# A change to a kernel

A Trainium2 kernel in Tile. Each change is traced through the code before it is run; then its result is given, and at the end why.

## The inputs

From the reference program:

~~~python
D_MODEL = 1024
BATCH = 1
SEQ = 1024
DEPTH = 2
GRID_W = 64
CTX_LEN = 256
N_HEADS = 4
HEAD_DIM = 64
V_DIM = 2 * HEAD_DIM
QK_WIDTH = N_HEADS * 2 * HEAD_DIM
ATTN_WIDTH = N_HEADS * V_DIM
SSM_WIDTH = D_MODEL // 4
SSM_P = 16
SSM_G = SSM_WIDTH // SSM_P
SSM_N = 64
FNET_WIDTH = D_MODEL // 4
FNET_G = 4
FNET_C = FNET_WIDTH // FNET_G
MIX_WIDTH = ATTN_WIDTH + SSM_WIDTH + FNET_WIDTH
IN_WIDTH = 2 * QK_WIDTH + ATTN_WIDTH + SSM_WIDTH + FNET_WIDTH
D_FF = 4 * D_MODEL
Q_BLOCK = 128
ROPE_BASE = 10000.0
EPS = 1e-6
kernel_name = 'hybrid_diffattn_s5_fnet_dit_block'
~~~

The reference program's inputs, by name, type and shape:

~~~text
x: float32 [1, 1024, 1024]
c: float32 [1, 1024]
ctx: float32 [1, 256, 1024]
c_ctx: float32 [1024]
w_mod: float32 [2, 1024, 6144]
b_mod: float32 [2, 6144]
g_norm1: float32 [2, 1024]
w_in: float32 [2, 1024, 2048]
g_qnorm: float32 [2, 64]
g_knorm: float32 [2, 64]
lam_q1: float32 [2, 64]
lam_k1: float32 [2, 64]
lam_q2: float32 [2, 64]
lam_k2: float32 [2, 64]
g_subln: float32 [2, 128]
ssm_a_re: float32 [2, 2, 16, 64]
ssm_a_im: float32 [2, 2, 16, 64]
ssm_log_dt: float32 [2, 2, 16]
ssm_b_re: float32 [2, 2, 16, 64, 16]
ssm_b_im: float32 [2, 2, 16, 64, 16]
ssm_c_re: float32 [2, 2, 16, 16, 64]
ssm_c_im: float32 [2, 2, 16, 16, 64]
ssm_d: float32 [2, 256]
w_glu: float32 [2, 256, 256]
b_glu: float32 [2, 256]
w_fnet: float32 [2, 4, 64, 64]
w_out: float32 [2, 1024, 1024]
g_norm2: float32 [2, 1024]
w_ff1: float32 [2, 1024, 4096]
w_ff2: float32 [2, 4096, 1024]
~~~

## The kernel

This version passes the check below. Parts that the changes do not touch are left out, as marked.

~~~python
import math
from itertools import chain
from contextlib import ExitStack, contextmanager, nullcontext
import numpy as np
import concourse.bacc as bacc
import concourse.bass as bass
import concourse.tile as tile
from concourse import mybir
from concourse.bass_utils import run_bass_kernel_spmd
from concourse.masks import make_identity
F32 = mybir.dt.float32
F32R = mybir.dt.float32r
BF16 = mybir.dt.bfloat16
I32 = mybir.dt.int32
AF = mybir.ActivationFunctionType
ALU = mybir.AluOpType
AX = mybir.AxisListType
DEPTH = 2
D = 1024
SEQ = 1024
CTX = 256
TOK = SEQ + CTX
NH = 4
DH = 64
SG = 16
SN = 64
SP = 16
NCH = TOK // 8
FF = 4096
EPS = 1e-6
KD = D // 128
GROUPS = ((0, 512), (512, 512), (1024, 256))
_INS = ('x', 'c', 'ctx', 'c_ctx', 'w_mod', 'b_mod', 'g_norm1', 'w_in', 'g_qnorm', 'g_knorm',
# ... lines 34 to 39 left out
    row = (t // 64).astype(np.float32)[..., None]
# ... lines 41 to 58 left out
class Block:
    def __init__(self, ctx, tc, io, out):
        self.tc, self.nc, self.io, self.out = tc, tc.nc, io, out
        self.pools = {}
        self.n = 0
        self.smtag = 'sm'
        ctx.enter_context(self.scope(cst=1, psm=1, s5=16, kv=4, w4=8, r2=3, t2=4))
        self.pools['pd'] = ctx.enter_context(tc.tile_pool(name='pd', bufs=1, space=bass.MemoryType.DRAM))
    @contextmanager
    def scope(self, psum=None, **bufs):
        old = dict(self.pools)
        with ExitStack() as ctx:
            for n, b in bufs.items():
                self.pools[n] = ctx.enter_context(self.tc.tile_pool(name=self.nm(n + '_'), bufs=b, reuse_waits='tile'))
            for n, b in (psum or {}).items():
                self.pools[n] = ctx.enter_context(self.tc.tile_pool(
                    name=self.nm(n + '_'), bufs=b, space=bass.MemoryType.PSUM, reuse_waits='tile'))
            yield
        self.pools = old
    def dense(self, f, **bufs):
        return self.scope(psum={'b': 8 - f, 'f': f}, **bufs)
    def nm(self, s):
        self.n += 1
        return f'{s}{self.n}'
    def tl(self, pool, shape, dt=F32):
        return self.pools[pool].tile(list(shape), dt, tag=pool, name=self.nm(pool + '_t'))
    def s5(self, shape, dt=F32):
        return self.tl('s5', shape, dt)
    def w4(self, shape, dt=F32):
        return self.tl('w4', shape, dt)
    def r2(self, shape=(128, 512), dt=F32):
        return self.tl('r2', shape, dt)
    def t2(self, shape=(128, 512), dt=F32):
        return self.tl('t2', shape, dt)
    def bg(self, shape, dt=F32):
        return self.tl('bg', shape, dt)
    def pb(self, shape=(128, 512)):
        return self.tl('b', shape)
    def pf(self, shape=(128, 512)):
        return self.tl('f' if 'f' in self.pools else 'b', shape)
    def psmall(self, shape, tag, bufs, dt=F32):
        return self.pools['psm'].tile(list(shape), dt, tag=tag, name=self.nm(tag), bufs=bufs)
    def sm(self, cols, dt=F32):
        return self.psmall([128, 32], self.smtag, 5, dt)[:, 0:cols]
    def c1(self, shape, name, dt=F32):
        return self.pools['cst'].tile(list(shape), dt, tag=name, name=self.nm(name))
    def dram(self, shape, name):
        return self.pools['pd'].tile(list(shape), F32, tag=name, name=name)
    def rsqrt(self, x, y, n):
        self.nc.gpsimd.tensor_tensor(y, x, self.mhalf[:, 0:n], ALU.pow)
    def exp_exact(self, out, x, n):
        v = self.nc.vector
        k, r, p = (self.sm(n) for _ in range(3))
        e = self.sm(n, I32)
        v.tensor_scalar(r, x, -87.0, 88.7, ALU.max, ALU.min)
        v.tensor_scalar(k, r, 1.4426950408889634, 12582912.0, ALU.mult, ALU.add)
        v.tensor_scalar(k, k, -12582912.0, None, ALU.add)
# ... lines 116 to 122 left out
    def cmul(self, eng, o, a, b, t):
        eng.tensor_tensor(t[0], a[0], b[0], ALU.mult)
        eng.tensor_tensor(t[1], a[1], b[1], ALU.mult)
        eng.tensor_tensor(t[2], a[0], b[1], ALU.mult)
        eng.tensor_tensor(t[3], a[1], b[0], ALU.mult)
        eng.tensor_tensor(o[0], t[0], t[1], ALU.subtract)
        eng.tensor_tensor(o[1], t[2], t[3], ALU.add)
    def split(self, raw, h, l, eng=None):
        self.nc.scalar.copy(h, raw)
        (eng or self.nc.vector).tensor_tensor(l, raw, h, ALU.subtract)
    def load_raw(self):
        nc, io = self.nc, self.io
        dma = nc.sync.dma_start
        scr = self.bg((128, 11, 32))
        ab = self.bg((32, 2, 128))
        rows = self.bg((128, 128))
        bm = self.bg((96, 128))
        small = []
        for j, n in enumerate(('ssm_a_re', 'ssm_a_im')):
            for l in range(2):
                small.append((ab[l * 16:l * 16 + 16, j].rearrange('g (d n) -> g d n', d=2), io[n][l].rearrange('d g n -> g d n')))
        for l in range(2):
            for d in range(2):
                small.append((scr[d * 64:d * 64 + 64, 2, l * 16:l * 16 + 16], io['ssm_log_dt'][l, d:d + 1].to_broadcast([64, 16])))
        small.append((rows[0:8], io['c'].rearrange('o (k p) -> (o k) p', p=128)))
        small.append((rows[8:16], io['c_ctx'].rearrange('(k p) -> k p', p=128)))
        o = 16
        for n, m in (('g_norm1', 16), ('g_norm2', 16), ('b_glu', 4)):
            small.append((rows[o:o + m], io[n].rearrange('l (k p) -> (l k) p', p=128)))
            o += m
        small.append((rows[52:54], io['g_subln']))
        small.append((bm, io['b_mod'].rearrange('l (k p) -> (l k) p', p=128)))
        xv = io['x'].rearrange('o (c i) d -> (o c) i d', i=8)
        cv = io['ctx'].rearrange('o (c i) d -> (o c) i d', i=8)
        raw = []
        for t in range(10):
# ... lines 159 to 165 left out
            for a, b in small[t * 2:t * 2 + 2]:
                dma(a, b)
        return raw, rows, bm, scr, ab
    def setup(self, rows, bm):
        nc, io = self.nc, self.io
        self.idn = self.c1([128, 128], 'idn')
# ... lines 172 to 176 left out
        th = self.bg((16, 128))
        nc.scalar.activation(th, rows[0:16], AF.Tanh, scale=0.5)
        nc.vector.scalar_tensor_tensor(rows[0:16], th, 1.0, rows[0:16], ALU.add, ALU.mult)
        p = self.pb((128, 54))
        nc.tensor.transpose(p, rows[0:54], self.idn[0:54, 0:54])
        self.vc = self.c1([128, 54], 'vc')
        nc.vector.tensor_copy(self.vc, p)
# ... lines 184 to 189 left out
        self.gsub = self.c1([128, 2], 'gsub')
        p = self.pb((128, 96))
        nc.tensor.transpose(p, bm, self.idn[0:96, 0:96])
        self.bmod = self.c1([128, 2, 48], 'bmod')
        nc.vector.tensor_copy(self.bmod, p.rearrange('p (l k) -> p l k', l=2))
        self.mod = [self.c1([128, 48, 2], f'mod{l}') for l in range(DEPTH)]
        self.am = [[self.c1([128, KD, 2], f'am{l}{j}') for j in range(2)] for l in range(DEPTH)]
        self.XD = self.dram([KD, 128, TOK], 'XD')
        self.MD = self.dram([KD, 128, TOK], 'MD')
        self.QD = self.dram([10, 2, 128, 512], 'QD')
        self.KD = self.dram([NH, 2, 128, TOK], 'KD')
        self.UF = self.dram([TOK, 512], 'UF')
        self.HD = self.dram([SG, SP, 8, NCH], 'HD')
        self.PD = [self.dram([8, 128, 2, 4, 128], f'PD{l}') for l in range(DEPTH)]
# ... lines 204 to 208 left out
    def lambdas(self):
        nc, io = self.nc, self.io
        lam = self.bg((128, 4, 2, 64))
        for j, n in enumerate(('lam_q1', 'lam_k1', 'lam_q2', 'lam_k2')):
            nc.sync.dma_start(lam[:, j].rearrange('p l d -> p (l d)'),
                              io[n].rearrange('(o l) d -> o (l d)', o=1).to_broadcast([128, 128]))
        pr = self.bg((128, 2, 2, 64))
        for j in range(2):
            nc.vector.tensor_tensor(pr[:, j], lam[:, 2 * j], lam[:, 2 * j + 1], ALU.mult)
        s = self.sm(4)
        nc.vector.reduce_sum(s.rearrange('p (j l) -> p j l', j=2), pr, axis=AX.X)
        e = self.sm(4)
        self.exp_exact(e, s, 4)
        self.nlam = self.c1([128, 2], 'nlam')
# ... lines 223 to 227 left out
    def xtiles(self):
        t = [self.tl('kv', [128, 2, TOK]) for _ in range(4)]
        return [t[k // 2][:, k % 2] for k in range(KD)]
    def load_x(self, raws):
        nc, io = self.nc, self.io
        X = self.xtiles()
        ssq = self.c1([128, 10], 'ssq0')
        rb = []
        for g, (s, w) in enumerate(GROUPS):
            nt = w // 128
            raw = raws[g * 4:g * 4 + nt]
            for t, r in enumerate(raw):
                jk = self.tl('qk', [128, D], BF16)
                nc.scalar.activation(jk, r, AF.Square, accum_out=ssq[:, g * 4 + t:g * 4 + t + 1])
            for k in range(KD):
                p = self.pb()
                for t in range(nt):
                    nc.tensor.transpose(p[:, t * 128:(t + 1) * 128], raw[t][:, k * 128:(k + 1) * 128], self.idn)
                if k % 2:
                    nc.vector.tensor_copy(X[k][:, s:s + w], p[:, :w])
                else:
                    nc.scalar.copy(X[k][:, s:s + w], p[:, :w])
        ms, rs = self.sm(10), self.sm(10)
        nc.vector.tensor_scalar(ms, ssq, 1.0 / D, EPS, ALU.mult, ALU.add)
        self.rsqrt(ms, rs, 10)
        for g, (s, w) in enumerate(GROUPS):
            rb.append(self.norm_rb(rs[:, g * 4:], w))
        return X, rb
    def mod_apply(self, l, j0, nb, pv):
# ... lines 257 to 262 left out
        for m, gn in ((1, self.gn1), (4, self.gn2)):
            lo, hi = max(j0, m * 8), min(j0 + nb, m * 8 + 8)
            if lo < hi:
                nc.vector.scalar_tensor_tensor(self.am[l][m // 4][:, lo - m * 8:hi - m * 8], self.mod[l][:, lo:hi, :], 1.0,
                                               gn[:, l, lo - m * 8:hi - m * 8].unsqueeze(2).to_broadcast([128, hi - lo, 2]),
                                               ALU.add, ALU.mult)
    def mod_first(self, l):
# ... lines 270 to 281 left out
        for b in range(2):
            ps = [self.pf((4, 512)) for _ in range(2)]
            for k in range(KD):
# ... lines 285 to 294 left out
                for j in range(2):
                    for e in range(2):
                        nc.tensor.matmul(ps[j], cs[:, k], w[e][:, j * 512:j * 512 + 512],
                                         start=(k == 0 and e == 0), stop=(k == KD - 1 and e == 1))
            pt = self.pb((128, 8, 4))
            for j in range(2):
                o = self.tl('qk', (4, 512))
# ... lines 302 to 305 left out
        return W0
    def mod_rest(self, l, blocks, wt, at, dve, n=512, gate=False):
        nc, io = self.nc, self.io
        nb = n // 128
        def reduce(b, acc):
            if gate:
                r = self.sm(8).rearrange('p (i v) -> p i v', v=2)
                for v in range(2):
                    p = self.pf((128, 4, 128))
                    for i in range(nb):
                        nc.tensor.transpose(p[:, i], acc[v][:, i * 128:i * 128 + 128], self.idn)
                    nc.vector.reduce_sum(r[:, :, v], p, axis=AX.X)
                self.mod_apply(l, b * nb, nb, r)
                return
            p = self.pf((128, nb, 2))
            for i in range(nb):
                for v in range(2):
                    nc.tensor.matmul(p[:, i, v:v + 1], acc[v][:, i * 128:i * 128 + 128], self.ones[:, 0:1],
                                     start=(i + v == 0), stop=(i + v == nb), skip_group_check=True)
            self.mod_apply(l, b * nb, nb, p)
        prev = None
        for b in blocks:
            if n < 512 and prev is not None:
                reduce(*prev)
                prev = None
            acc = [at([128, n]) for _ in range(2)]
            for k in range(KD):
                w = wt([128, n])[:, 0:n]
                with self.tc.issue_after(self.fetched.ins) if gate else nullcontext():
                    nc.sync.dma_start(w, io['w_mod'][l, k * 128:(k + 1) * 128, b * n:(b + 1) * n])
                for v in range(2):
# ... lines 337 to 347 left out
                if k % 2 == 1:
                    yield
                if prev is not None and k == 3:
                    reduce(*prev)
                    prev = None
# ... lines 353 to 356 left out
    def mod_pe(self, l, blocks):
        nc, io = self.nc, self.io
        bursts = [(b, hf) for b in blocks for hf in range(2)]
        def load(i):
            b, hf = bursts[i]
            ws = []
            for q in range(4):
                w = self.tl('t2' if i % 2 else ('r2', 'r2', 'r2', 'mw')[q], [128, 512])
                nc.sync.dma_start(w, io['w_mod'][l, (hf * 4 + q) * 128:(hf * 4 + q + 1) * 128, b * 512:b * 512 + 512])
                ws.append(w)
            return ws
        nxt = load(0)
        yield
        for i, (b, hf) in enumerate(bursts):
            ws = nxt
            if i + 1 < len(bursts):
                nxt = load(i + 1)
            if hf == 0:
                p = self.pb()
            for q in range(4):
                nc.tensor.matmul(p[q * 32:q * 32 + 32], self.cw[:, hf * 4 + q], ws[q], start=(hf == 0), stop=(hf == 1),
                                 skip_group_check=True)
            yield
            if hf:
                o = self.bg((128, 512))
                nc.scalar.copy(o, p)
                pt = self.pb((128, 4, 4, 32))
                for j in range(4):
                    nc.tensor.transpose(pt[:, j].rearrange('p q v -> p (q v)'), o[:, j * 128:j * 128 + 128], self.idn)
                r = self.sm(8).rearrange('p (j v) -> p j v', v=2)
                nc.vector.reduce_sum(r, pt[:, :, :, 0:2].rearrange('p j q v -> p j v q'), axis=AX.X)
                self.mod_apply(l, b * 4, 4, r)
                yield
    def norm_rb(self, rs, w):
        nc = self.nc
        dg = self.t2()
        for t in range(w // 128):
            nc.vector.tensor_scalar(dg[:, t * 128:(t + 1) * 128], self.idn, rs[:, t:t + 1], None, ALU.mult)
        rb = self.pb()
        nc.tensor.matmul(rb[:, :w], self.ones, dg[:, :w], start=True, stop=True)
        return rb
    def norm_stats(self, X, s, w):
# ... lines 399 to 401 left out
        for k in range(KD):
# ... lines 403 to 411 left out
            yield
        ps = self.pb((128, nt))
        for t in range(nt):
            nc.tensor.matmul(ps[:, t:t + 1], acc[0][:, t * 128:(t + 1) * 128], self.ones[:, 0:1],
                             start=(t == 0), stop=(t == nt - 1), skip_group_check=True)
        ms, rs = self.sm(nt), self.sm(nt)
        nc.vector.tensor_scalar(ms, ps, 1.0 / D, EPS, ALU.mult, ALU.add)
        self.rsqrt(ms, rs, nt)
        yield
        yield self.norm_rb(rs, w)
    def norm(self, X, H, L, s, w, A, B):
        for rb in self.norm_stats(X, s, w):
            yield
        self.norm_apply(X, H, L, s, w, rb[:, :w], A, B)
        yield
    def norm_apply(self, X, H, L, s, w, rb, A, B, shared=True):
        nc = self.nc
        v = 0 if s < SEQ else 1
        for k in range(KD):
            t = self.t2()
            nc.vector.scalar_tensor_tensor(t[:, :w], X[k][:, s:s + w], A[:, k, v:v + 1], rb, ALU.mult, ALU.mult)
            nc.scalar.activation(H[k][:, s:s + w], t[:, :w], AF.Identity, bias=B[:, k, v:v + 1])
            if shared and k in (1, 4):
                nc.scalar.activation(t[:, :w], t[:, :w], AF.Identity, bias=B[:, k, v:v + 1])
                nc.gpsimd.tensor_tensor(L[k][:, s:s + w], t[:, :w], H[k][:, s:s + w], ALU.subtract)
            else:
                nc.vector.scalar_tensor_tensor(L[k][:, s:s + w], t[:, :w], B[:, k, v:v + 1], H[k][:, s:s + w],
                                               ALU.add, ALU.subtract)
    def norm1(self, X, rb, between):
        with self.tc.high_priority():
            W0 = self.mod_first(0)
            H, L = self.pairs()
            chunks = ((0, 256), (256, 256), (512, 512), (1024, 256))
            for s, w in chunks[:1]:
                self.norm_apply(X, H, L, s, w, rb[0][:, s:s + w], self.am[0][0], self.mod[0][:, 0:8, :], False)
        for s, w in chunks[1:]:
            o = s % 512
            self.norm_apply(X, H, L, s, w, rb[s // 512][:, o:o + w], self.am[0][0], self.mod[0][:, 0:8, :], False)
            if s == 256:
                for _ in between:
                    pass
        return H, L, W0
    def pairs(self):
        t = [self.s5([128, TOK], F32R) for _ in range(2 * KD)]
        return t[0:4] + t[8:12], t[4:8] + t[12:16]
    def spill(self, X):
        for k in range(KD):
            self.nc.sync.dma_start(self.XD[k], X[k])
    def rope_tables(self, l):
# ... lines 461 to 464 left out
        self.gq, self.rope = [], []
        for j, n in enumerate(('g_qnorm', 'g_knorm')):
            g = self.c1([128, 64], f'g{j}')
            nc.sync.dma_start(g, io[n][l:l + 1, :].to_broadcast([128, 64]))
# ... lines 469 to 474 left out
            tb = self.tl('rt', [128, 2, 8, 64])
            for h, (a, w) in enumerate(((cs, g), (sn, gs))):
                w = w.rearrange('p (s d) -> p s d', s=2).unsqueeze(1).to_broadcast([128, 8, 2, 32])
                nc.vector.tensor_tensor(tb[:, h].rearrange('p t (s d) -> p t s d', s=2), a, w, ALU.mult)
            self.rope.append(tb)
    def qk_post(self, p, j, t, dst):
        nc = self.nc
        v = nc.vector
# ... lines 483 to 485 left out
        nc.scalar.activation(sq, p, AF.Square)
        ss, rs = self.sm(8), self.sm(8)
        v.reduce_sum(ss, sq, axis=AX.X)
        v.tensor_scalar(ss, ss, 1.0 / DH, EPS, ALU.mult, ALU.add)
        self.rsqrt(ss, rs, 8)
        if t < 8:
            tc, ts = (self.rope[j][:, h, t].unsqueeze(1).to_broadcast([128, 8, 64]) for h in range(2))
            v.tensor_tensor(dst, n, tc, ALU.mult)
            halves = [x.rearrange('p h (s d) -> p h s d', s=2) for x in (sq, n, ts)]
            v.tensor_tensor(halves[0], halves[1][:, :, ::-1], halves[2], ALU.mult)
            v.tensor_tensor(dst, dst, sq, ALU.add)
        else:
            v.tensor_tensor(dst, n, self.gq[j].unsqueeze(1).to_broadcast([128, 8, 64]), ALU.mult)
        v.tensor_tensor(dst, dst, rs.unsqueeze(2).to_broadcast([128, 8, 64]), ALU.mult)
    def stack(self, dst, x):
        nc = self.nc
        p = self.pb((128, 4, 128))
        for h in range(NH):
            nc.tensor.transpose(p[:, h], x[:, 2 * h:2 * h + 2].rearrange('p m d -> p (m d)'), self.idn)
        st = [self.t2((128, 4, 128), F32R) for _ in range(2)]
        self.split(p, *st)
        for e in range(2):
            nc.sync.dma_start(dst[e], st[e].bitcast(F32))
    def in_weights(self, l, j, ks=range(KD), eng=None):
        W = []
        for k in ks:
            r = self.r2()
            self.fetched = self.nc.sync.dma_start(r, self.io['w_in'][l, k * 128:(k + 1) * 128, j * 512:(j + 1) * 512])
            w = self.w4([128, 2, 512], F32R)
            self.split(r, w[:, 0], w[:, 1], eng)
            W.append(w)
        return W
    def in_proj(self, l, H, L, V, W0, pre):
# ... lines 519 to 521 left out
        for j in (3, 1, 0):
            W = W0 if j == 3 else self.in_weights(l, j)
            for t in range(10):
                if last and t >= 8 and j == 0:
                    continue
                if j == 3 and t and pre is not None:
                    next(pre, None)
                cols = 256 if (last and t >= 8 and j == 3) else 512
                ts = slice(t * 128, (t + 1) * 128)
                p = self.pb()
                n = 0
                for k in range(KD):
                    for a, b in ((H[k], 0), (L[k], 0), (H[k], 1)):
                        nc.tensor.matmul(p[:, :cols], a[:, ts], W[k][:, b, :cols], start=(n == 0), stop=(n == 23))
                        n += 1
                if j < 2:
                    q = self.tl('qk', (128, 8, 64))
                    self.qk_post(p.rearrange('p (h d) -> p h d', h=8), j, t, q)
                    late.append(([self.KD[:, e, :, ts].rearrange('h p c -> p h c') if j else
                                  self.QD[t, e].rearrange('p (h c) -> p h c', h=NH) for e in range(2)], q))
                else:
                    f = self.t2()
                    nc.scalar.copy(f[:, :cols], p[:, :cols])
                    if t < 8:
                        nc.sync.dma_start(self.UF[0:SEQ].rearrange('(p i) c -> i p c', i=8)[7 - t], f)
                    else:
                        for i4 in range(4):
                            r = SEQ + (15 - t - (t - 8) * 3 - i4) * 32
                            nc.sync.dma_start(self.UF[r:r + 32, 0:cols], f[i4 * 32:i4 * 32 + 32, :cols])
                if len(late) > 2:
                    self.stack(*late.pop(0))
                yield
        W = self.in_weights(l, 2)
        for half in range(2):
            for t in range(10):
                ts = slice(t * 128, (t + 1) * 128)
                p = self.pb()
                n = 0
                for k in range(4 * half, 4 * half + 4):
                    for a, b in ((H[k], 0), (L[k], 0), (H[k], 1)):
                        nc.tensor.matmul(p, a[:, ts], W[k][:, b], start=(n == 0), stop=(n == 11))
                        n += 1
                if half == 0:
                    if t % 5 == 0:
                        V.append(self.tl('kv', [128, 5, 512]))
                    nc.scalar.copy(V[t // 5][:, t % 5], p)
                else:
                    v = V[t // 5][:, t % 5]
                    nc.vector.tensor_tensor(v, v, p, ALU.add)
                if t % 2 and late:
                    self.stack(*late.pop(0))
                if t % 2:
                    yield
    def attention(self, l, V):
        nc = self.nc
        ST = []
        def load_k(h):
            ST.append([self.s5([128, TOK], F32R) for _ in range(2)])
            for m in range(2):
                for e in range(2):
                    nc.sync.dma_start(ST[h][m][e * 64:e * 64 + 64].bitcast(F32), self.KD[h, e, m * 64:m * 64 + 64])
        def load_q(t, pool='qs'):
            QS = [self.tl(pool, [128, 2, 4, 128], F32R) for _ in range(2)]
            for e in range(2):
                src = self.QD[t, e].rearrange('(m d) c -> d m c', m=2)
                for r in range(2):
                    dst = QS[e][r * 64:r * 64 + 64].rearrange('p m h c -> p m (h c)')
                    nc.sync.dma_start(dst.bitcast(F32), src)
            return QS
        def scores(h, t, QS, n):
            full = t < 8
            def product(dst, m, a, b):
                for e in range(2):
                    nc.tensor.matmul(dst, QS[e][:, m, h], ST[h][m][:, a:b], start=(e == 0), stop=(e == 1))
            C = self.pb((128, 2, CTX))
            for m in range(2):
                product(C[:, m], m, SEQ, TOK)
            mx = self.psmall([128, 2, 2], 'mx', 4)
            sm = self.psmall([128, 2, 2], 'es', 5)
            nc.vector.tensor_reduce(mx[:, :, 0], C, AX.X, ALU.max, negate=True)
            PR = [E[m][n % 4] for m in range(2)]
            for m in range(2):
                if full:
                    S = self.tl('s', [128, SEQ])
                    for a in (0, 512):
                        product(S[:, a:a + 512], m, a, a + 512)
                    nc.vector.tensor_reduce(mx[:, m, 1:2], S, AX.X, ALU.max, negate=True)
                    nc.vector.tensor_tensor(mx[:, m, 0:1], mx[:, m, 0:1], mx[:, m, 1:2], ALU.min)
                    nc.scalar.activation(PR[m][:, 0:SEQ], S, AF.Exp, bias=mx[:, m, 0:1], accum_out=sm[:, m, 1:2])
                nc.scalar.activation(PR[m][:, SEQ:TOK], C[:, m], AF.Exp, bias=mx[:, m, 0:1], accum_out=sm[:, m, 0:1])
            if full:
                nc.vector.tensor_tensor(sm[:, :, 0], sm[:, :, 0], sm[:, :, 1], ALU.add)
            return PR, sm
        def combine(h, t, PR, sm):
            k0 = 0 if t < 8 else SEQ
            r = self.psmall([128, 2], 'rr', 4)
            nc.vector.reciprocal(r, sm[:, :, 0])
            nc.vector.scalar_tensor_tensor(r[:, 1:2], sm[:, 0, 0:1], r[:, 1:2], self.nlam[:, l:l + 1], ALU.mult, ALU.mult)
            k1 = TOK - (512 if l else 0)
            nc.vector.scalar_tensor_tensor(PR[0][:, k0:k1], PR[1][:, k0:k1], r[:, 1:2], PR[0][:, k0:k1], ALU.mult, ALU.add)
            if k1 < TOK:
                nc.gpsimd.tensor_scalar(PR[1][:, k1:], PR[1][:, k1:], r[:, 1:2], None, ALU.mult)
                nc.gpsimd.tensor_tensor(PR[0][:, k1:], PR[0][:, k1:], PR[1][:, k1:], ALU.add)
            return PR[0], r[:, 0:1]
        def values(h, t, PR, r0, AX4, ssq, n):
            WT = WTS[n % 2]
            full = t < 8
            po = self.pb((128, 384))
            o = po[:, 256:384]
            for s, w in ((SEQ, CTX), (0, 512), (512, 512))[:3 if full else 1]:
                p = po[:, 0:256] if s == SEQ else self.pb()
                for c in range(0, w, 128):
                    nc.tensor.transpose(p[:, c:c + 128], PR[:, s + c:s + c + 128], self.idn)
                nc.scalar.copy(WT[:, s:s + w], p[:, :w])
            ks = (8, 9, 0, 1, 2, 3, 4, 5, 6, 7)[:10 if full else 2]
            for c, kt in enumerate(ks):
                nc.tensor.matmul(o, WT[:, kt * 128:(kt + 1) * 128], V[kt // 5][:, kt % 5, h * 128:(h + 1) * 128],
                                 start=(c == 0), stop=(c == len(ks) - 1))
            nc.vector.tensor_scalar(AX4[:, h], o, r0, None, ALU.mult)
            jk = self.tl('jk', [128, 128])
            nc.scalar.activation(jk, AX4[:, h], AF.Square, accum_out=ssq[:, h:h + 1])
            if h == NH - 1:
                ms, rs = self.sm(4), self.sm(4)
                nc.vector.tensor_scalar(ms, ssq, 1.0 / 128, EPS, ALU.mult, ALU.add)
                self.rsqrt(ms, rs, 4)
                nc.gpsimd.tensor_tensor(AX4, AX4, rs.unsqueeze(2).to_broadcast([128, NH, 128]), ALU.mult)
        def finish(t, AX4, pool='ot'):
            p = self.pb((128, 4, 128))
            for a in range(NH):
                nc.tensor.transpose(p[:, a], AX4[:, a], self.idn)
            OT = self.tl(pool, [128, 4, 128])
            nc.scalar.activation(OT, p, AF.Copy, scale=self.gsub[:, l:l + 1])
            nc.sync.dma_start(self.MD[0:NH, :, t * 128:(t + 1) * 128].rearrange('h p c -> p h c'), OT)
        pend, done = [], []
# ... lines 656 to 660 left out
        E = [[self.s5([128, TOK]) for _ in range(4)] for _ in range(2)]
        ww = self.tl('kv', [128, 2, TOK])
        WTS = [ww[:, i] for i in range(2)]
        for i, t in enumerate(order):
            QS = nxt
# ... lines 666 to 669 left out
            for h in range(NH):
                old = pend.pop(0) if len(pend) > 2 else None
                if old is not None:
                    w = combine(*old[:4])
                pend.append((h, t, *scores(h, t, QS, i * NH + h), AX4, ssq, i * NH + h))
                if old is not None:
                    values(*old[:2], *w, *old[4:])
                if h == 2 and len(done) > 1:
                    finish(*done.pop(0))
                yield
            done.append((t, AX4))
# ... lines 681 to 685 left out
    def ssm_setup(self, scr, raw):
        nc, io = self.nc, self.io
        v = nc.vector
        N = 32
# ... lines 690 to 707 left out
        kr = self.bg([128, 2, 9, N])
        for j, (q, o) in enumerate(((0.25, math.pi / 2), (0.0, 0.0))):
            k, r = kr[:, 0], kr[:, 1]
            v.tensor_scalar(k, ang, 1 / (2 * math.pi), q, ALU.mult, ALU.add)
# ... lines 712 to 716 left out
            v.tensor_scalar(r, r, o, 3.1415925, ALU.add, ALU.min)
            v.tensor_scalar(r, r, -3.1415925, None, ALU.max)
            nc.scalar.activation(cs[:, j], r, AF.Sin)
        e = nc.vector
        PW = self.bg([128, 9, 2, N])
# ... lines 722 to 726 left out
        for a in (1, 2, 4):
            tm = [pw[:, i, 0:a] for i in range(4)]
            src = PW[:, 1:1 + a]
            mul = [PW[:, a, j].unsqueeze(1).to_broadcast([128, a, N]) for j in range(2)]
            dst = PW[:, 1 + a:1 + 2 * a]
            self.cmul(e, (dst[:, :, 0], dst[:, :, 1]), (src[:, :, 0], src[:, :, 1]), mul, tm)
        den, nr, t0, t1 = (scr[:, 7 + i] for i in range(4))
        ab = (PW[:, 1, 0], PW[:, 1, 1])
# ... lines 735 to 739 left out
        e.tensor_scalar(nr, ab[0], -1.0, None, ALU.add)
        for j, (a, b, op) in enumerate(((nr, ab[1], ALU.add), (ab[1], nr, ALU.subtract))):
            e.tensor_tensor(t0, a, ar, ALU.mult)
            e.tensor_tensor(t1, b, ai, ALU.mult)
# ... lines 744 to 749 left out
        for l in range(2):
            ls = slice(l * 16, l * 16 + 16)
            PT = self.bg([128, 2, 8, 2, SG])
            for a in range(2):
# ... lines 754 to 757 left out
        WT = self.tl('pt', [128, 26, 2, N])
# ... lines 759 to 763 left out
        for i, o, n, k in ((0, 2, 2, 1), (0, 4, 4, 2), (0, 8, 4, 3), (4, 12, 4, 3), (16, 18, 2, 5), (16, 20, 4, 6), (16, 24, 2, 7)):
            tm = [pw[:, j, 0:n] for j in range(4)]
            mul = [cs[:, j, k + 1].unsqueeze(1).to_broadcast([128, n, N]) for j in range(2)]
            src, dst = WT[:, i:i + n], WT[:, o:o + n]
            self.cmul(e, (dst[:, :, 0], dst[:, :, 1]), (src[:, :, 0], src[:, :, 1]), mul, tm)
        for l in range(2):
            for b in (0, 4):
                WS = self.tl('pu', [128, 4, 52, 2])
                nc.scalar.copy(WS, WT[:, :, :, l * 16 + b * 2:l * 16 + b * 2 + 8].rearrange('p k j (b g) -> p b (k j) g', g=2))
                nc.sync.dma_start(self.WD[l][b:b + 4].rearrange('b p k j g -> p b (k j g)'), WS.rearrange('p b k g -> p b (k g)'))
    def ssm_weights(self, l, dma):
        nc, io = self.nc, self.io
        v = nc.vector
        if l == 0:
# ... lines 778 to 782 left out
            v.tensor_copy(self.Dd, p)
        ls = slice(l * 16, l * 16 + 16)
        bb = self.bg((128, 2, SG, SP))
        for j, n in enumerate(('ssm_b_re', 'ssm_b_im')):
            for d in range(2):
                dma.dma_start(bb[d * 64:d * 64 + 64, j], io[n][l, d].rearrange('g n p -> n g p'))
        tb = [self.bg([128, 2, SG, SP]) for _ in range(2)]
        BB = self.bg([128, 2, SG, SP])
# ... lines 791 to 793 left out
        CC = self.bg([128, 2, SG, SP])
        for j, n in enumerate(('ssm_c_re', 'ssm_c_im')):
            for b in range(2):
                r = self.bg((128, 2, 64))
# ... lines 798 to 802 left out
    def ssm_params(self, l, eng, eng2):
        nc = self.nc
        PT = self.tl('pt', [128, 2, 8, 2, SG])
        nc.sync.dma_start(PT, self.TD[l])
        lo, hi = slice(0, 64), slice(64, 128)
        small = 'bh' if 'bh' in self.pools else 'bg'
        def products(b):
            gs = slice(b * 2, b * 2 + 2)
            sh = [128, 2, 8, SP]
            BW = self.tl('bw', [128, 264])
            BC = BW[:, 0:160].rearrange('p (e g q) -> p e g q', e=5, g=2)
            WT = BW[:, 160:264].rearrange('p (k j g) -> p j g k', k=26, j=2)
# ... lines 815 to 821 left out
            BV = self.bg([128, 2, 2, 128])
            R = self.bg([128, 2, 2, 128])
            oo = ([BV[:, j] for j in range(2)], [R[:, :, j] for j in range(2)])
            for h, (a, c, dst) in enumerate(((pv, bb, oo[0]), (pr, cc, oo[1]))):
                o = [d.rearrange('p g (i q) -> p g i q', q=SP) for d in dst]
                for i, op in enumerate((ALU.subtract, ALU.add)):
                    en = nc.vector if l == 0 and h == 1 and b % 2 == 0 else eng
                    en.tensor_tensor(tm[0], a[0], c[i], ALU.mult)
                    en.tensor_tensor(tm[1], a[1], c[1 - i], ALU.mult)
                    en.tensor_tensor(o[i], tm[0], tm[1], op)
            (nc.vector if l == 0 and b % 2 == 0 else eng).tensor_scalar(R[:, :, 1], R[:, :, 1], -1.0, None, ALU.mult)
            eng.tensor_scalar(BC[:, 4], BC[:, 3], -1.0, None, ALU.mult)
            return BC, WT, BV, R
        def kernels(b, BC, WT, BV, R):
            g0 = b * 2
            VT = self.tl(small, [128, 2, 2, 128])
# ... lines 838 to 842 left out
            KF = self.tl(small, [16, 2, 15 * SP])
# ... lines 844 to 861 left out
        def twists(b, BC, WT, BV, R):
            TB = self.tl(small, [128, 2, 2, NCH])
# ... lines 864 to 884 left out
        for b in range(9):
            cur = products(b) if b < 8 else None
            if prev is not None:
                kernels(b - 1, *prev)
                twists(b - 1, *prev)
            prev = cur
            yield
    def ssm(self, l):
        nc, io = self.nc, self.io
        last = l == DEPTH - 1
        c0 = 32 if last else 0
        work = self.tl('kv', [128, 2, 8, NCH])
        HH = work[:, 0]
        ut = self.tl('kv', [128, 2560])
        U = ut[:, 0:2048].rearrange('c (j f) -> c j f', j=8)
        for h in range(2):
            nc.sync.dma_start(U[:, :, h * 128:h * 128 + 128],
                              self.UF[0:SEQ, h * 128:h * 128 + 128].rearrange('(c j) f -> c j f', j=8))
        def x1(i, part=128):
            return work[0:part, 1, 2 * i:2 * i + 2]
        def load(b):
            PA = self.tl('pa', [128, 2, 5, 128])
            nc.sync.dma_start(PA[:, :, 1:5], self.PD[l][b])
            kw = self.KW[l][b]
            for g in range(2):
                w = kw[:, g, 0:128]
                w = bass.AP(w.tensor, w.offset, [(SP, 8), *w.ap])
                nc.sync.dma_start(PA[:, g, 0], w)
            CS = self.bg([128, 2, 2, NCH])
            nc.sync.dma_start(CS, self.CD[l][b])
            return PA, CS
        def states(b, PA, CS):
            g0 = b * 2
            uc = ut[0:32, 2304:2560].rearrange('c (j f) -> c j f', j=8)
            nc.sync.dma_start(uc, self.UF[SEQ:TOK, g0 * 16:g0 * 16 + 32].rearrange('(j c) f -> c j f', c=32))
            UC = x1(2, 32)[:, :, 0:128]
            UM = ut[:, 2048:2304].rearrange('c (g f) -> c g f', g=2)
            for dst, src in ((UC, uc), (UM, U[:, :, g0 * 16:g0 * 16 + 32])):
                for g in range(2):
                    nc.scalar.copy(dst[:, g].rearrange('c (j q) -> c j q', j=8), src[:, :, g * 16:g * 16 + 16])
            p = self.pf((128, 2, NCH))
            for g in range(2):
                nc.tensor.transpose(p[:, g, 0:32], UC[:, g], self.idn[0:32, 0:32])
                nc.tensor.transpose(p[:, g, 32:160], UM[:, g], self.idn)
            UT = x1(b % 2)
            nc.scalar.copy(UT, p)
            VS = self.bg([128, 2, 2, NCH])
            for g in range(2):
                p = self.pf((128, 2, NCH))
                for j in range(2):
                    nc.tensor.matmul(p[:, j], PA[:, g, 1 + j], UT[:, g], start=True, stop=True)
                nc.scalar.copy(VS[0:64, :, g], p[0:64])
                nc.scalar.copy(VS[64:128, :, g, 0:32], p[64:128, :, 0:32][:, :, ::-1])
# ... lines 938 to 951 left out
            S = VS
            nc.vector.memset(S[0:64, :, :, 0:1], 0.0)
            nc.vector.memset(S[64:128, :, :, 31:32], 0.0)
            for j, op in enumerate((ALU.subtract, ALU.add)):
                a, c = T1[:, j], T2[:, 1 - j]
                nc.vector.tensor_tensor(S[0:64, j, :, 1:160], a[0:64, :, 0:159], c[0:64, :, 0:159], op)
                if not last:
                    nc.vector.tensor_tensor(S[64:128, j, :, 0:31], a[64:128, :, 0:31][:, :, ::-1],
                                            c[64:128, :, 0:31][:, :, ::-1], op)
# ... lines 961 to 963 left out
        def readout(b, PA, UT, S):
            g0 = b * 2
            y = self.pf((128, 2, NCH))
            for g in range(2):
                nc.tensor.matmul(y[:, g, c0:], PA[:, g, 0], UT[:, g, c0:], start=True, stop=False)
                nc.tensor.matmul(y[:, g, c0:], PA[:, g, 3], S[:, 0, g, c0:], start=False, stop=False)
                nc.tensor.matmul(y[:, g, c0:], PA[:, g, 4], S[:, 1, g, c0:], start=False, stop=True)
            yv = y[:, :, c0:]
            sq, y4 = (x1(2 + i)[:, :, c0:] for i in range(2))
# ... lines 973 to 984 left out
        for b in range(9):
            cur = (b, states(b, *nxt)) if b < 8 else None
            yield
            if prev is not None:
                readout(prev[0], *prev[1])
            if b < 7:
# ... lines 991 to 994 left out
    def glu(self, l):
# ... lines 996 to 1004 left out
        for o in range(2):
            for (s, w) in GROUPS[:2 if last else 3]:
                hv = [hT[k][:, s // 128:s // 128 + 4, 32:160] if s < SEQ else hT[k][:, :, 0:32] for k in range(2)]
                sh = (128, 4, 128) if s < SEQ else (128, 8, 32)
                z = self.pb(sh)
                for k in range(2):
                    nc.tensor.matmul(z, wg[:, k, o * 128:o * 128 + 128], hv[k], start=(k == 0), stop=(k == 1))
                th = self.w4(sh)
                nc.scalar.activation(th, z, AF.Tanh, bias=self.bgl[:, l, o:o + 1])
                nc.vector.scalar_tensor_tensor(th, th, 1.0, hv[o], ALU.add, ALU.mult)
                nc.sync.dma_start(self.MD[4 + o][:, s:s + w], th.rearrange('p a b -> p (a b)'))
            yield
    def fnet(self, l):
# ... lines 1018 to 1027 left out
        for hf in range(2):
            for s in range(2):
                nc.tensor.matmul(p[:, hf, s], d64[:, s], wb[:, hf], start=True, stop=True)
        BD = self.tl('fb', [128, 2, 256])
        nc.vector.tensor_copy(BD.rearrange('p h c -> p (h c)'), p.rearrange('p h s c -> p (h s c)'))
        MM = self.tl('kv', [128, 2, TOK])
        M = [MM[:, b] for b in range(2)]
        v = nc.vector
        fx = self.UF[0:SEQ, 256:512].rearrange('(h q p) c -> q p h c', h=2, q=4)
        ps = [[self.pf() for _ in range(2)] for _ in range(2)]
        yield
# ... lines 1039 to 1050 left out
        for hf in range(2):
            X = [self.bg([128, 512]) for _ in range(2)]
            for e in range(2):
                nc.scalar.copy(X[e], ps[hf][e])
            P, Q = self.pf((128, 2, 256)), self.pf((128, 2, 256))
            for e in range(2):
                nc.tensor.matmul(P[:, e], BD[:, hf, 0:128], X[e][:, 0:256], start=True, stop=True)
            for e in range(2):
                nc.tensor.matmul(Q[:, e], BD[:, hf, 128:256], X[e][:, 256:512], start=True, stop=True)
            nc.tensor.matmul(Q[:, 0, 0:1], BD[:, hf, 0:128], X[0][:, 256:257], start=True, stop=True, skip_group_check=True)
            pc = self.bg([128, 2, 256])
            nc.scalar.copy(pc, P)
            dst = M[hf][:, 0:SEQ].rearrange('c (i e p) -> c e p i', i=4, e=2)
            pv, qv = (a.rearrange('c e (p i) -> c e p i', i=4) for a in (pc, Q))
            for e in range(2):
                v.tensor_tensor(dst[:, e, 0:64], pv[:, e], qv[:, e], ALU.add)
            v.tensor_tensor(dst[:, 1, 64:128], pv[:, 1, ::-1, ::-1], qv[:, 1, ::-1, ::-1], ALU.subtract)
            v.tensor_tensor(dst[:, 0, 64:128, 1:4], pv[:, 0, ::-1, 3:0:-1], qv[:, 0, ::-1, 3:0:-1], ALU.subtract)
            v.tensor_tensor(dst[:, 0, 65:128, 0], pv[:, 0, 63:0:-1, 0], qv[:, 0, 63:0:-1, 0], ALU.subtract)
            nc.scalar.copy(M[hf][:, 0:1], pc[:, 0, 0:1])
            nc.scalar.copy(M[hf][:, 64:65], Q[:, 0, 0:1])
            yield
        if not last:
            tc_ = self.tl('ft', [128, 2, 512])
            nc.sync.dma_start(tc_, io['k_dftc'])
            f = self.bg([128, 2, 256])
            nc.sync.dma_start(f, self.UF[SEQ:TOK, 256:512].rearrange('(e p) c -> p e c', e=2))
            for hf in range(2):
                p = self.pf()
                for e in range(2):
                    nc.tensor.matmul(p, f[:, e, hf * 128:hf * 128 + 128], tc_[:, e], start=(e == 0), stop=(e == 1))
                X = self.bg([128, 512])
                nc.scalar.copy(X, p)
                p = self.pf((128, 256))
                for e in range(2):
                    nc.tensor.matmul(p, BD[:, hf, e * 128:e * 128 + 128], X[:, e * 256:e * 256 + 256],
                                     start=(e == 0), stop=(e == 1))
                nc.scalar.copy(M[hf][:, SEQ:TOK], p)
            yield
        n = SEQ if last else TOK
        for hf in range(2):
            nc.sync.dma_start(self.MD[6 + hf][:, 0:n], M[hf][:, 0:n])
    def out_proj(self, l, fill):
        nc, io = self.nc, self.io
        groups = GROUPS if l < DEPTH - 1 else ((0, 512), (512, 256), (768, 256))
        X = self.xtiles()
        H, L = self.pairs()
        wo = io['w_out'][l].rearrange('(k p) c -> p k c', p=128)
        def mix(g):
            s, w = groups[g]
            for k in range(KD):
                r = self.r2()
                nc.sync.dma_start(r[:, :w], self.MD[k][:, s:s + w])
                self.split(r[:, :w], H[k][:, s:s + w], L[k][:, s:s + w])
        def weights(c):
            W = [self.tl('w4' if c < 4 else 'wo', [128, KD, 128], F32R) for _ in range(2)]
            for a in range(2):
                r = self.r2((128, 4, 128))
                nc.sync.dma_start(r, wo[:, a * 4:a * 4 + 4, c * 128:(c + 1) * 128])
                self.split(r, W[0][:, a * 4:a * 4 + 4], W[1][:, a * 4:a * 4 + 4])
            return W
        W = {0: weights(0)}
        mix(0)
        norms = []
        for g, (s, w) in enumerate(groups):
            v = 0 if s < SEQ else 1
            norms.append(self.norm(X, H, L, s, w, self.am[l][1], self.mod[l][:, 24:32, :]))
            for c in range(KD):
                if g == 0 and c + 1 < KD:
                    W[c + 1] = weights(c + 1)
                if g < 2 and c == 5:
                    mix(g + 1)
                xs = X[c][:, s:s + w]
                nc.sync.dma_start(xs, self.XD[c][:, s:s + w])
                p = self.pb()
                n = 0
                for k in range(KD):
# ... lines 1128 to 1130 left out
                nc.vector.scalar_tensor_tensor(xs, p[:, :w], self.mod[l][:, 16 + c, v:v + 1], xs, ALU.mult, ALU.add)
                if g == 0 and c == 1:
                    self.rest()
                if g or c > 4:
                    self.step(fill)
                next(norms[g])
# ... lines 1137 to 1139 left out
    def ffn(self, l, X, H, L, pre, fill, tail):
# ... lines 1141 to 1145 left out
        def up(f):
            W = [self.w4([128, KD, 128], F32R) for _ in range(2)]
            for a in range(2):
                r = self.r2((128, 4, 128))
                self.fetched = nc.sync.dma_start(r, w1[:, a * 4:a * 4 + 4, f * 128:(f + 1) * 128])
                self.split(r, W[0][:, a * 4:a * 4 + 4], W[1][:, a * 4:a * 4 + 4])
            return W
        def first(W, hid, g):
            s, w = GROUPS[g]
            p = self.pb()
            q = 0
            for k in range(KD):
                for a, b in ((0, H), (0, L), (1, H)):
                    nc.tensor.matmul(p[:, :w], W[a][:, k], b[k][:, s:s + w], start=(q == 0), stop=(q == 23))
                    q += 1
            t = self.t2()
            nc.scalar.activation(t[:, :w], p[:, :w], AF.Relu)
            nc.vector.tensor_tensor(t[:, :w], p[:, :w], t[:, :w], ALU.mult)
            self.split(t[:, :w], hid[0][:, s:s + w], hid[1][:, s:s + w])
        def down(f):
            W = [self.w4([128, D], F32R) for _ in range(2)]
            for a in range(2):
                r = self.r2()
                nc.sync.dma_start(r, w2[f * 128:(f + 1) * 128, a * 512:(a + 1) * 512])
                self.split(r, W[0][:, a * 512:(a + 1) * 512], W[1][:, a * 512:(a + 1) * 512])
            return W
        def second(parts, c, g):
            s, w = GROUPS[g]
            cs = slice(c * 128, (c + 1) * 128)
            p = self.pb()
            n = 3 * len(parts)
            for q in range(n):
                hid, W = parts[q // 3]
                a, b = ((0, 0), (0, 1), (1, 0))[q % 3]
                nc.tensor.matmul(p[:, :w], W[a][:, cs], hid[b][:, s:s + w], start=(q == 0), stop=(q == n - 1))
            xs = X[c][:, s:s + w]
            nc.vector.scalar_tensor_tensor(xs, p[:, :w], self.mod[l][:, 40 + c, g // 2:g // 2 + 1], xs, ALU.mult, ALU.add)
# ... lines 1183 to 1223 left out
        for _ in range(8):
# ... lines 1225 to 1239 left out
    def store_part(self, X, o, i, a, copy):
        p = self.pb()
        for k in range(4):
            self.nc.tensor.transpose(p[:, k * 128:(k + 1) * 128], X[a * 4 + k][:, i * 128:(i + 1) * 128], self.idn)
        copy(o[:, a * 512:(a + 1) * 512], p)
# ... lines 1245 to 1266 left out
    def step(self, gen, n=1):
        old, self.smtag = self.smtag, 'smf'
        for _ in range(n):
            next(gen, None)
        self.smtag = old
    def mixers(self, l):
        if l == 0:
            with self.scope(pt=1, bh=2, bw=3):
                yield from self.ssm_params(0, self.nc.gpsimd, self.nc.vector)
        with self.scope(fb=1, ft=2):
            yield from self.fnet(l)
        with self.scope(pa=2):
            yield from self.ssm(l)
    def early(self, l):
        with self.scope(bg=3, ac=4):
            yield from self.mod_rest(l, range(12), self.bg, lambda z: self.tl('ac', z), lambda b, v: True, gate=True)
        with self.scope(bg=4, bw=1, pt=1):
            self.ssm_weights(l, self.nc.sync)
            yield
            yield from self.ssm_params(l, self.nc.gpsimd, self.nc.gpsimd)
    def run(self):
        W0 = [None] * DEPTH
        tail = None
        for l in range(DEPTH):
            with self.dense(4, bg=7, qk=3, rope=1, rt=2):
# ... lines 1292 to 1306 left out
                V = []
# ... lines 1308 to 1329 left out
def kernel(**inputs):
# ... lines 1331 to 1334 left out
    io = {n: nc.dram_tensor(f'in_{n}_dram', list(a.shape), F32, kind='ExternalInput').ap() for n, a in arrays.items()}
    shape = list(arrays['x'].shape)
    out = nc.dram_tensor('out_0_dram', shape, F32, kind='ExternalOutput').ap()
# ... lines 1338 to 1344 left out
~~~

## The check

Each version is built for the chip and then run in the instruction-level simulator with its race detector on. The run must end, and the outputs must be finite and agree with the reference within bounds. A version can fail by a data race, a semaphore race, a deadlock, NaN or inf, wrong values, a read of memory that it has not written, or a refusal by the build. The simulator fills memory that was never written with NaN and refuses most reads of bytes that still belong to an earlier tile. Tile gives a tile its slot at its first write; tiles of one tag take their slots in the order in which the code first writes them, while other ready work may be reordered; a deadlock over slots is found when the kernel is built. The race detector takes semaphore waits and drains, with what follows from them, as order. Queue order serves between TensorE's matmuls and transposes, except in the row-tile case below; on another engine it does not order a compute instruction's write after an earlier compute instruction's read, whatever the distance. It also counts as data races, when nothing orders them, two engines on one PSUM bank and 32-partition quadrant, reads included; two matmuls from different row tiles of one tiling mode into one bank and quadrant; and two Pool instructions in which different Q7 cores both read or both write the same 16 partitions, the cores being counted from each operand's start partition. A wait on an engine's compute instruction covers its earlier compute instructions. Most reads of SBUF or PSUM bytes last written under another tensor's name are refused, padding included.

## Change 1, to the kernel above

~~~diff
--- before.py
+++ after.py
@@ -577,9 +577,13 @@
         ST = []
         def load_k(h):
             ST.append([self.s5([128, TOK], F32R) for _ in range(2)])
-            for m in range(2):
-                for e in range(2):
-                    nc.sync.dma_start(ST[h][m][e * 64:e * 64 + 64].bitcast(F32), self.KD[h, e, m * 64:m * 64 + 64])
+            for e in range(2):
+                src = self.KD[h, e].rearrange('(m d) c -> d m c', m=2)
+                for r in range(2):
+                    rows = slice(r * 64, r * 64 + 64)
+                    nc.sync.dma_start(ST[h][e][rows, 0:SEQ].rearrange('d (m c) -> d m c', m=2).bitcast(F32),
+                                      src[:, :, r * 512:r * 512 + 512])
+                    nc.sync.dma_start(ST[h][r][e * 64:e * 64 + 64, SEQ:TOK].bitcast(F32), src[:, r, SEQ:TOK])
         def load_q(t, pool='qs'):
             QS = [self.tl(pool, [128, 2, 4, 128], F32R) for _ in range(2)]
             for e in range(2):
@@ -590,12 +594,18 @@
             return QS
         def scores(h, t, QS, n):
             full = t < 8
-            def product(dst, m, a, b):
-                for e in range(2):
-                    nc.tensor.matmul(dst, QS[e][:, m, h], ST[h][m][:, a:b], start=(e == 0), stop=(e == 1))
+            def latent(S, m):
+                for q, (e, f) in enumerate(((0, 0), (1, 0), (0, 1))):
+                    for r in range(2):
+                        rows = slice(r * 64, r * 64 + 64)
+                        ins = nc.tensor.matmul(S[:, r * 512:r * 512 + 512], QS[e][rows, m, h],
+                                               ST[h][f][rows, m * 512:m * 512 + 512], start=(q == 0), stop=(q == 2))
+                        if q or r:
+                            self.tc.keep_in_program_order(ins)
             C = self.pb((128, 2, CTX))
             for m in range(2):
-                product(C[:, m], m, SEQ, TOK)
+                for e in range(2):
+                    nc.tensor.matmul(C[:, m], QS[e][:, m, h], ST[h][m][:, SEQ:TOK], start=(e == 0), stop=(e == 1))
             mx = self.psmall([128, 2, 2], 'mx', 4)
             sm = self.psmall([128, 2, 2], 'es', 5)
             nc.vector.tensor_reduce(mx[:, :, 0], C, AX.X, ALU.max, negate=True)
@@ -603,8 +613,7 @@
             for m in range(2):
                 if full:
                     S = self.tl('s', [128, SEQ])
-                    for a in (0, 512):
-                        product(S[:, a:a + 512], m, a, a + 512)
+                    latent(S, m)
                     nc.vector.tensor_reduce(mx[:, m, 1:2], S, AX.X, ALU.max, negate=True)
                     nc.vector.tensor_tensor(mx[:, m, 0:1], mx[:, m, 0:1], mx[:, m, 1:2], ALU.min)
                     nc.scalar.activation(PR[m][:, 0:SEQ], S, AF.Exp, bias=mx[:, m, 0:1], accum_out=sm[:, m, 1:2])
~~~

### Trace

1. The diff, hunk by hunk.
- Hunk 1, `load_k`: the same two `s5` tiles `[128, TOK]` F32R per head. Four DMAs become eight. Columns `0:SEQ` of `ST[h][e]` get a new layout; columns `SEQ:TOK` get their own DMA. The source is DRAM tile `KD`.
- Hunk 2, `scores`: `product` is replaced by `latent`, six K=64 matmuls on partitions 0:64 and 64:128 into PSUM tile `S`, with `keep_in_program_order`. The matmuls into `C` are written inline.
- Hunk 3: `latent(S, m)` replaces two `product` calls. No pool, tag or tile size changes.

2. What `KD` holds. `stack` transposes `x[:, 2*h:2*h+2]` as `(m d)`, so the rows of `p[:, h]` are m·64+d. `split(p, *st)` gives st[0]=hi and st[1]=lo, and `dst[e]` is `KD[:, e, :, ts]`. So `KD[h, e]` is `[128 (m d), 1280]`, hi for e=0 and lo for e=1. With j=1 the `continue` (only for `j == 0`) never fires, so t=0..9 write all 1280 columns.

3. Latent DMA. `src` is `[d=64, m=2, c=1280]`, and `src[:, :, r*512:r*512+512]` is `[64, 2, 512]`. The destination `ST[h][e][rows, 0:1024]` as `d (m c) -> d m c` is `[64, 2, 512]`.
- e=0, r=0: `ST[h][0][0:64, m*512+c]` = Khi[m, d, c].
- e=0, r=1: `ST[h][0][64:128, m*512+c]` = Khi[m, d, 512+c].
- e=1, r=1: `ST[h][1][64:128, m*512+c]` = Klo[m, d, 512+c].
Does an SBUF-side later dim step partitions? The m step is 512 elements inside the row; the step over rows sits on the DRAM side. Runs are 2 KiB, 128 descriptors per DMA. After `bitcast(F32)` both sides are F32, so the sync queue casts nothing.

4. Context DMA. `ST[h][r][e*64:e*64+64, 1024:1280]` gets `src[:, r, 1024:1280]`, `[64, 256]`. Here r plays the part of m. The old line put `KD[h, e, m*64:m*64+64]` at rows `e*64` of `ST[h][m]`, which is the same content in these columns: hi on rows 0:64, lo on rows 64:128.

5. Is every byte written exactly once? For `ST[h][0]`: columns 0:1024 come from (e=0, r=0) and (e=0, r=1); columns 1024:1280 come from (e=0, r=0) on rows 0:64 and (e=1, r=0) on rows 64:128. For `ST[h][1]`: columns 0:1024 come from e=1, r=0 and 1; columns 1024:1280 come from r=1, e=0 and 1. The four rectangles per tile are disjoint and cover 128×1280, all under the tile's own name.

6. Does slot order on tag `s5` change? The first write to `ST[h][0]` is at (e=0, r=0), and to `ST[h][1]` at (e=0, r=1). That is 0 then 1, as before. The lines that call `load_k` are left out. The tile count on `s5` stays 8 `ST` plus 8 `E`, equal to `s5=16`.

7. `C` products. `QS[e][r*64+d, m, h]` holds Q_e[m, d] on both halves, since `load_q` copies one `src` for both r. `QS[e][:, m, h]` against `ST[h][m][:, SEQ:TOK]` contracts 128 rows: Q_e·Khi + Q_e·Klo. These are the operands and flags of the removed `product(C[:, m], m, SEQ, TOK)`. The m=0 group ends before the m=1 `start` clears the bank's bits, and the data stay.

8. `latent` by hand, m=1:
- q=0, r=0: `S[:, 0:512]` = Qhi[1] (rows 0:64) · `ST[h][0][0:64, 512:1024]` = Khi[1], keys 0:512, start.
- q=0, r=1: `S[:, 512:1024]` = Qhi[1] (rows 64:128) · Khi[1], keys 512:1024, start.
- q=1: Qlo·Khi is added to each half.
- q=2: Qhi·Klo from `ST[h][1]` is added, stop.
For m=0 the moving columns are 0:512, which hold m=0. Column j of `S` is key j, as `values` expects. Both operands start at the same partition, 0 or 64, with K=64, M=128, N=512.

9. Do the two interleaved groups disturb each other's written-bits? `S` is `[128, 1024]` fp32, 4 KiB per partition, two banks. PSUM tiles are padded to whole banks, so columns 0:512 are bank A and columns 512:1024 are bank B. The Trainium skill, "PSUM — Partial Sum Buffer", states that a first matmul clears only the bank holding its output. The start at q=0, r=1 therefore clears bank B and leaves A's bits set, so q=1 and q=2 add in both banks.

10. Do two row tiles meet in one bank? Rows 0:64 write only bank A of `S`, and rows 64:128 write only bank B. Inside one `latent` call each bank sees a single row tile, so queue order serves.

11. Across calls: the next `S` may reuse the slot. The `bufs` of tag `s` are in left-out lines. Within a slot, r=0 lands on the lower bank and r=1 on the upper on every trip (n=0, a middle n, the last full tile), so the pairing of bank and row tile is fixed. The new tile's first write also follows the release of the old one, after its `tensor_reduce` and `Exp` reads. The neighbours on TensorE (`C`, the transposes in `values`, the `o` group, and any interleaved filler) write other live PSUM tiles, and live tiles do not share a bank.

12. Readers of `S`. `tensor_reduce(mx[:, m, 1:2], S, ...)` depends on all six matmuls through Tile's tracking. The Trainium skill, "TensorE: Matmul & The Clock Gate", states that matmuls start and end in program order, so a wait on the last covers both banks. The `Exp` read needs `mx[:, m, 0:1]`, which follows the reduce, so VectorE and ScalarE do not overlap on `S`.

13. Accuracy. The old sum had four terms, the new one drops Qlo·Klo for latent keys. That term is the product of two rounding residuals, far below the remaining terms. `in_proj` and `ffn` build their sums from hi·hi, lo·hi and hi·lo, so the inputs of these scores already carry an error of that order.

14. Build. `keep_in_program_order` is a new name, and the Trainium skill does not say what it does. It is called on five of six matmuls, never the first; here these edges along code order link only matmuls into one `S` tile and form no cycle. On F32R matmuls with K=64 at partition 64, the TensorE page allows a row position of 64 when both operands start there and the output starts at partition 0. Whether the simulator accepts two open groups in one tile without `skip_group_check` is not settled by the printed lines; the groups lie in different banks.

15. Weighing. Layout, coverage, flags and slot order close in steps 3 to 9, and no fault is certain. The riskiest new access is the pair of row-tile matmuls into `S`, closed by `S[:, r * 512:r * 512 + 512]`, which ties each row tile to its own bank. The residual risks, in order, are a refusal by the build from step 14, a reported row-tile race, and the tolerance. The version is expected to pass.

Verdict before the run: it passes the check (chance of passing: 80 in 100).

### Result

The version passed the check. It also gave the right result on a Trainium2 chip.

## Why change 1 passed

A near version failed with a data race:

~~~text
PsumBankConflict: PSUM bank conflict (core 0): PE WRITE(b_t775_3923) and the earlier PE WRITE(b_t775_3923) both use PSUM bank 4, partitions 0-31, and nothing orders them: the earlier instruction is PE instruction #1482 and engine PE is only synchronized with PE instructions through #1462. PSUM collision: two Tensor Engine matmuls from different row tiles (stationary operands at SBUF partitions 0 and 64, tiling mode 64x128) write the same PSUM bank quadrant (partitions 0-127 and 0-127) without ordering. The PE array runs different row tiles of one tiling mode concurrently; on trn2 this is NRT error 1004 (PSUM_COLLISION) at 4 or more fp32 columns per matmul and silently wrong sums at 1-2 colum [cut]
~~~

From that version to this one:

~~~diff
--- before.py
+++ after.py
@@ -581,7 +581,8 @@
                 src = self.KD[h, e].rearrange('(m d) c -> d m c', m=2)
                 for r in range(2):
-                    nc.sync.dma_start(ST[h][e][r * 64:r * 64 + 64, 0:SEQ].rearrange('d (m c) -> d m c', m=2).bitcast(F32),
+                    rows = slice(r * 64, r * 64 + 64)
+                    nc.sync.dma_start(ST[h][e][rows, 0:SEQ].rearrange('d (m c) -> d m c', m=2).bitcast(F32),
                                       src[:, :, r * 512:r * 512 + 512])
-                nc.sync.dma_start(ST[h][e][:, SEQ:TOK].bitcast(F32), self.KD[h, e, :, SEQ:TOK])
+                    nc.sync.dma_start(ST[h][r][e * 64:e * 64 + 64, SEQ:TOK].bitcast(F32), src[:, r, SEQ:TOK])
         def load_q(t, pool='qs'):
             QS = [self.tl(pool, [128, 2, 4, 128], F32R) for _ in range(2)]
@@ -594,31 +595,16 @@
         def scores(h, t, QS, n):
             full = t < 8
-            if full:
-                C = self.pb((128, 2, CTX))
-                S = [self.tl('s', [128, SEQ]) for _ in range(2)]
-            else:
-                C = self.tl('s', [128, SEQ]).rearrange('p (m c) -> p m c', m=2)[:, :, 0:CTX]
-            def product(r, m, q):
-                rows = slice(r * 64, r * 64 + 64)
-                if m == 2:
-                    m, a, w, dst = r, SEQ, CTX, C[:, r]
-                else:
-                    a, w, dst = m * 512, 512, S[m][:, r * 512:r * 512 + 512]
-                e, f = ((0, 0), (1, 0), (0, 1))[q]
-                return nc.tensor.matmul(dst, QS[e][rows, m, h], ST[h][f][rows, a:a + w], start=(q == 0), stop=(q == 2))
-            if full:
-                work = [[(r, m, q) for m in ms for q in range(3)] for r, ms in enumerate(((2, 0, 1), (0, 2, 1)))]
-            else:
-                work = [[(r, 2, q) for q in range(3)] for r in range(2)]
-            at = [0, 0]
-            first = True
-            while work[0] or work[1]:
-                r = 0 if work[0] and (not work[1] or at[0] <= at[1]) else 1
-                x = work[r].pop(0)
-                at[r] += 288 if x[1] == 2 else 544
-                ins = product(*x)
-                if not first:
-                    self.tc.keep_in_program_order(ins)
-                first = False
+            def latent(S, m):
+                for q, (e, f) in enumerate(((0, 0), (1, 0), (0, 1))):
+                    for r in range(2):
+                        rows = slice(r * 64, r * 64 + 64)
+                        ins = nc.tensor.matmul(S[:, r * 512:r * 512 + 512], QS[e][rows, m, h],
+                                               ST[h][f][rows, m * 512:m * 512 + 512], start=(q == 0), stop=(q == 2))
+                        if q or r:
+                            self.tc.keep_in_program_order(ins)
+            C = self.pb((128, 2, CTX))
+            for m in range(2):
+                for e in range(2):
+                    nc.tensor.matmul(C[:, m], QS[e][:, m, h], ST[h][m][:, SEQ:TOK], start=(e == 0), stop=(e == 1))
             mx = self.psmall([128, 2, 2], 'mx', 4)
             sm = self.psmall([128, 2, 2], 'es', 5)
@@ -627,7 +613,9 @@
             for m in range(2):
                 if full:
-                    nc.vector.tensor_reduce(mx[:, m, 1:2], S[m], AX.X, ALU.max, negate=True)
+                    S = self.tl('s', [128, SEQ])
+                    latent(S, m)
+                    nc.vector.tensor_reduce(mx[:, m, 1:2], S, AX.X, ALU.max, negate=True)
                     nc.vector.tensor_tensor(mx[:, m, 0:1], mx[:, m, 0:1], mx[:, m, 1:2], ALU.min)
-                    nc.scalar.activation(PR[m][:, 0:SEQ], S[m], AF.Exp, bias=mx[:, m, 0:1], accum_out=sm[:, m, 1:2])
+                    nc.scalar.activation(PR[m][:, 0:SEQ], S, AF.Exp, bias=mx[:, m, 0:1], accum_out=sm[:, m, 1:2])
                 nc.scalar.activation(PR[m][:, SEQ:TOK], C[:, m], AF.Exp, bias=mx[:, m, 0:1], accum_out=sm[:, m, 0:1])
             if full:
~~~

The risk lies in the K=64 matmuls whose operands start at SBUF partition 0 or 64. The deciding rule stands in the message and in the Trainium skill, "PSUM — Partial Sum Buffer", which agree: different row tiles of one tiling mode must not write one bank and quadrant together, and queue order does not separate them.

The line that keeps it right is the destination `S[:, r * 512:r * 512 + 512]`. `S` is 1024 fp32 columns, two banks, so rows 0:64 write only the first bank and rows 64:128 only the second. `C`, 2×256 fp32 columns, is a single bank and is written with full 128-row operands, `QS[e][:, m, h]` against `ST[h][m][:, SEQ:TOK]`, which the context DMA supplies with hi on rows 0:64 and lo on rows 64:128.

The near version row-tiled the context too: for `m == 2` it set `dst` to `C[:, r]` with `QS[e][rows, m, h]`. When `full`, `C = self.pb((128, 2, CTX))`, so both row tiles wrote one bank. The message names two PE writes to `b_t775_3923`, a tile of pool `b`, in bank 4, with stationary operands at partitions 0 and 64; these are likely the `C[:, 0]` and `C[:, 1]` groups. `keep_in_program_order` stood there as well and did not prevent it.

The trace in hindsight. The forecast was right. Steps 9 and 10 decided it: each row tile has its own bank of `S`. Step 7 noted that `C` keeps 128-row operands but did not name this as the protection against the conflict the near version met.

Step 6 rested on the left-out callers of `load_k`, step 11 on the left-out `bufs` of tag `s`, step 14 on unknown builder behaviour, and step 13 on an estimate without numbers.

The result settles these for the given inputs: the build accepts `keep_in_program_order`, the simulator accepts two open groups in different banks without `skip_group_check`, no row-tile race was reported, and dropping Qlo·Klo stays within bounds. The chip run also gave the right result.

To carry over. When a 128-row matmul is split into row tiles at partitions 0 and 64, compute the PSUM bank of each row tile's destination: slices of one 2 KiB tile share a bank, and program order on TensorE does not separate row tiles there.
